# A change to a kernel

A Trainium2 kernel in raw Bass. Each change is traced through the code before it is run; then its result is given, and at the end why.

## The inputs

From the reference program:

~~~python
D_MODEL = 1024
BATCH = 1
SEQ = 512
DEPTH = 2
DEC_BATCH = 8
DEC_SEQ = 4
PAST_LEN = 4096
PAGE_SIZE = 128
N_MIXERS = 2
N_MLA_LAYERS = (DEPTH + 1) // 2
N_SWA_LAYERS = DEPTH // 2
RMS_EPS = 1e-6
ROPE_THETA = 10000.0
Q_BLOCK = 128
MLA_HEADS = 8
Q_LORA = 384
KV_LORA = 256
QK_NOPE = 128
QK_ROPE = 64
V_HEAD = 128
MLA_ROW = KV_LORA + QK_ROPE
MLA_SCALE = 1.0 / math.sqrt(QK_NOPE + QK_ROPE)
SWA_HEADS = 16
SWA_KV_HEADS = 4
SWA_GROUP = SWA_HEADS // SWA_KV_HEADS
SWA_HEAD_DIM = 64
WINDOW = 128
SWA_SCALE = 1.0 / math.sqrt(SWA_HEAD_DIM)
N_GROUPS = 4
EXPERTS_PER_GROUP = 8
N_EXPERTS = N_GROUPS * EXPERTS_PER_GROUP
TOP_K_IN_GROUP = 2
D_FF_EXPERT = 512
MOE_BLOCK = 128
kernel_name = 'hybrid_mla_swa_hmoe_step'
~~~

The reference program's inputs, by name, type and shape:

~~~text
x_prompt: float32 [1, 512, 1024]
x_sample: float32 [8, 4, 1024]
cache_mla: float32 [1, 320, 128, 320]
cache_swa_kv: float32 [1, 8, 128, 2, 4, 64]
page_table: int32 [8, 32]
norm_mix: float32 [2, 1024]
norm_ffn: float32 [2, 1024]
norm_final: float32 [1024]
mla_w_a: float32 [1, 1024, 704]
mla_q_norm: float32 [1, 384]
mla_wq_b: float32 [1, 384, 1536]
mla_kv_norm: float32 [1, 256]
mla_wkv_b: float32 [1, 256, 2048]
mla_wo: float32 [1, 1024, 1024]
swa_wqkv: float32 [1, 1024, 1536]
swa_bqkv: float32 [1, 1536]
swa_sinks: float32 [1, 16]
swa_wo: float32 [1, 1024, 1024]
swa_bo: float32 [1, 1024]
moe_w_group: float32 [2, 1024, 4]
moe_b_group: float32 [2, 4]
moe_w_expert: float32 [2, 1024, 32]
moe_b_expert: float32 [2, 32]
moe_w_gate: float32 [2, 32, 1024, 512]
moe_w_up: float32 [2, 32, 1024, 512]
moe_w_down: float32 [2, 32, 512, 1024]
~~~

## The kernel

This version passes the check below. Parts that the changes do not touch are left out, as marked.

~~~python
from contextlib import ExitStack
import concourse.bass as bass
from concourse import mybir
F32 = mybir.dt.float32
I32 = mybir.dt.int32
U32 = mybir.dt.uint32
# ... lines 7 to 12 stand in the diff
SEQ, NB, NT = 512, 8, 4
NS = NB * NT
PT = SEQ // P
TILES = PT + 1
TOK = SEQ + NS
QL, CL, DR = 384, 256, 64
ROW = CL + DR
# ... lines 20 to 25 stand in the diff
PIECES, BY_ACT, BY_DVE = 9, 4, 5
AT_STEP = ((0, 1), (2,), (3,), (4,), (5,), (6,), (7,), (8,))
SH, SKV, SD = 16, 4, 64
# ... lines 29 to 31 left out
SWA_SCALE = 1.0 / SD ** 0.5
QKV = (SH + 2 * SKV) * SD
NE, NG, EG = 32, 4, 8
FF = 512
# ... lines 36 to 41 left out
NEG = -1e30
# ... lines 43 to 49 left out
DMA = 16
# ... lines 51 to 61 left out
EVENTS = {
    "pool": "moe_done z_clear bo_added",
    "vector": """x_pad meansq h_ready hTb a_ms rows_ready cT_ready kv_dve qr_ready
# ... lines 65 to 78 stand in the diff
    "qkr_ready": ("kv_dve", BY_DVE * PAIRS),
    "wk_ev": ("qr_ready", PAIRS),
    "wscore_ev": ("pT_m_ready", UNITS),
    "wp_norm": ("o_m_ready", UNITS),
# ... lines 83 to 109 left out
TRANSFERS = {
    "pool": """gain_in consts_in xn_out0 xn_out1 gathered0 gathered1 scattered0 scattered1 late_pages0 late_pages1
        mlaconst_in swaconst_in""",
    "sync": """x_first_in x_in w_a_in w_a_late_in wqp_in wkp_in pages0 pages1 wkvb_in wo_in rows_out gu0_in gu1_in gu2_in
        d0_in d1_in d2_in wqkv_in wo_w_in y_out0 y_out1 state_out windows_out cacheb_in ptab_in rw_in
        ybuf0 ybuf1 ybuf2""",
}
POOLS = TRANSFERS["pool"].split()
# ... lines 118 to 127 stand in the diff
    return slice(start, start + size) if isinstance(start, int) else bass.ds(start, size)
def rows_of(T):
    return NS if isinstance(T, int) and T == PT else P
class Arena:
    def __init__(self, mem, start, end):
        self.mem, self.at, self.end = mem, start, end
    def take(self, *shape, dt=F32):
        n = 1
        for size in shape:
            n *= size
        v = self.mem[:, self.at:self.at + n]
        self.at += n
        assert self.at <= self.end, (self.at, self.end)
        if dt is not F32:
            v = v.bitcast(dt)
        if len(shape) == 2:
            v = v.rearrange("p (a b) -> p a b", a=shape[0])
        elif len(shape) == 3:
            v = v.rearrange("p (a b c) -> p a b c", a=shape[0], b=shape[1])
        elif len(shape) == 4:
            v = v.rearrange("p (a b c d) -> p a b c d", a=shape[0], b=shape[1], c=shape[2])
        return v
def build(nc, a, o):
    with ExitStack() as ctx:
        WORDS = 53120
        mem = ctx.enter_context(nc.sbuf_tensor("mem", [P, WORDS], F32))
        ps = ctx.enter_context(nc.psum_tensor("ps", [P, 8, 512], F32))
        sig = {}
# ... lines 156 to 161 left out
        for name, (base, _) in LATER.items():
            sig[name] = sig[base]
        def happened(name, k):
            return k + AHEAD + (LATER[name][1] if name in LATER else 0)
        def landed(name, k):
            base, before = LATER.get(name, (name, 0))
            return (k + before if base in POOLS else k + before + AHEAD) * DMA
# ... lines 169 to 181 left out
        ident = keep.take(P)
        before = keep.take(P)
# ... lines 184 to 194 left out
        gain = keep.take(D)
# ... lines 196 to 207 left out
        rest = keep.at
        slot_at = [rest, rest + 3 * KD * FF, WORDS - 3 * KD * FF]
        wgt = [[mem[:, at + n * KD * FF:at + (n + 1) * KD * FF] for n in range(3)] for at in slot_at]
        work = rest + 6 * KD * FF
# ... lines 212 to 214 left out
        pages = [m.take(PAGES, ROW) for _ in range(2)]
# ... lines 216 to 221 left out
        cqT = m.take(3, TOK)
        cT = m.take(2, TOK)
        krT = [m.take(TOK) for _ in range(2)]
        m.at = max(m.at, work)
# ... lines 226 to 231 left out
        kvgain = m.take(CL)
        rt = m.take(4, DR // 2)
        causal = m.take(SEQ)
        ams = m.take(8)
        qnS = m.take(H, NS)
# ... lines 237 to 280 stand in the diff
        jstart = r.take(LIST)
        shift = r.take(TILES)
        onehot = [r.take(TILES, BLK) for _ in range(2)]
        fetch_at = [r.take(1, dt=I32) for _ in range(2)]
        store_at = [r.take(1, dt=I32) for _ in range(2)]
# ... lines 286 to 295 left out
        r.at = moe_end - 96 - P
# ... lines 297 to 309 left out
        for at in te_from:
            choice = Arena(mem, at, at + 2 * KD * BLK)
            te_both.append([choice.take(TILES, NE) for _ in range(5)])
        pages_flat = [mem[:, rest + n * PAGES * ROW:rest + (n + 1) * PAGES * ROW] for n in range(2)]
# ... lines 314 to 362 left out
        def _(sp):
# ... lines 364 to 375 left out
            wkv = a["mla_wkv_b"][0].rearrange("(k p) n -> p k n", p=P)
            def rows_out(T):
                sp.wait_ge(sig["rows_ready"], happened("rows_ready", T + 1))
                n = rows_of(T)
                dst = (o["mla_rows_sample"][0].rearrange("b t c -> (b t) c") if n == NS
                       else o["mla_rows_prompt"][0, 0][cols(T * P, P), :])
                sp.dma_start(dst, rowbuf[0:n, :]).then_inc(sig["rows_out"], DMA)
            def load_pages(b):
# ... lines 384 to 386 left out
                for n, j in enumerate(mine):
# ... lines 388 to 391 left out
                    sp.dma_start(pages[b % 2][:, j, :], a["cache_mla"][0][bass.ds(at[n], 1)].rearrange("a p c -> p (a c)")
                                 ).then_inc(sig[f"pages{b % 2}" if n < 8 else f"third_pages{b % 2}"], DMA)
            def load_pair(j):
                sp.wait_ge(sig["q_mm"], happened("q_mm", PIECES * j - 2))
                for hh in range(2):
                    head = (2 * j + hh) * (DN + DR)
                    sp.dma_start(wqp[:, :, hh * DN:(hh + 1) * DN], wq[:, :, head:head + DN]).then_inc(sig["wqp_in"], DMA)
                    sp.dma_start(wqp[:, :, 2 * DN + hh * DR:2 * DN + (hh + 1) * DR], wq[:, :, head + DN:head + DN + DR]
                                 ).then_inc(sig["wqp_in"], DMA)
                sp.wait_ge(sig["q_mm"], happened("q_mm", PIECES * j))
                sp.dma_start(wkp, wkv[:, :, j * 4 * DN:(j + 1) * 4 * DN]).then_inc(sig["wkp_in"], DMA)
# ... lines 403 to 409 left out
            with sp.Fori(0, PT) as T:
                rows_out(T)
# ... lines 412 to 425 stand in the diff
                    for n, kind in enumerate(("gate", "up")):
# ... lines 427 to 437 left out
                    sp.wait_ge(sig["wlong_mm"], happened("wlong_mm", 3 * PT + 1))
# ... lines 439 to 444 stand in the diff
                down(0, 2)
# ... lines 446 to 508 left out
            for T in range(TILES):
                sp.wait_ge(sig["y_ready"], happened("y_ready", T + 1))
                n = rows_of(T)
                dst = o["y_prompt"][0][T * P:(T + 1) * P, :] if T < PT else o["y_sample"].rearrange("b t d -> (b t) d")
# ... lines 513 to 518 left out
        def _(g):
# ... lines 520 to 529 left out
            def load_pages(b, par, first):
                with g.Fori(first, PAGES) as j:
                    page = g.value_load(ptab[0:1, bass.ds(b * PAGES + j, 1)], min_val=0, max_val=PHYS - 1)
                    g.dma_start(pages_flat[par][:, bass.ds(j * ROW, ROW)],
                                a["cache_mla"][0][bass.ds(page, 1)].rearrange("a p c -> p (a c)")
                                ).then_inc(sig[f"late_pages{par}"], DMA)
# ... lines 536 to 539 left out
            g.wait_ge(sig["oT_act"], happened("oT_act", H))
            g.dma_start(smask, a["c_smask"]).then_inc(sig["mlaconst_in"], DMA)
            g.dma_start(sel32, a["c_sel32"]).then_inc(sig["mlaconst_in"], DMA)
            for b in range(2, NB):
# ... lines 544 to 546 left out
                for n, j in enumerate(mine):
                    if n == 0:
                        g.wait_ge(sig["page_mm"], happened("page_mm", 3 * (b - 2) + 2))
                    if n == 8:
                        g.wait_ge(sig["pv_mm"], happened("pv_mm", b - 1))
                    g.dma_start(pages[b % 2][:, j, :], a["cache_mla"][0][bass.ds(at[n], 1)].rearrange("a p c -> p (a c)")
                                ).then_inc(sig[f"late_pages{b % 2}" if n < 8 else f"fourth_pages{b % 2}"], DMA)
            def experts(L):
# ... lines 555 to 562 left out
                    g.wait_ge(sig["swaconst_in"], landed("swaconst_in", 2))
# ... lines 564 to 569 stand in the diff
                    n = rows_of(T)
                    g.dma_start(rows_in[T * P:T * P + n, :], h_r[L][T][0:n, :]).then_inc(sig[f"xn_out{T % 2}"], DMA)
                if L:
                    g.wait_ge(sig["h_ready"], happened("h_ready", NORMED[3] + TILES))
                    g.dma_start(gain, row(a["norm_final"])).then_inc(sig["gain_in"], DMA)
# ... lines 575 to 579 left out
                def fetch(q, b):
# ... lines 581 to 585 left out
                    g.indirect_dma_start(out=xe[b][0:BLK, :], out_offset=None, in_=rows_in,
                                         in_offset=bass.IndirectOffsetOnAxis(ap=fetch_at[b][0:BLK, 0:1].bitcast(U32), axis=0),
                                         bounds_check=TOK - 1, oob_is_err=False).then_inc(sig[f"gathered{b}"], DMA)
                def store(e, b):
# ... lines 590 to 593 left out
                    g.indirect_dma_start(out=rows_back, out_offset=bass.IndirectOffsetOnAxis(ap=store_at[b][0:BLK, 0:1].bitcast(U32), axis=0),
                                         in_=ye[b][0:BLK, :], in_offset=None,
                                         bounds_check=2 * TOK - 1, oob_is_err=False).then_inc(sig[f"scattered{b}"], DMA)
# ... lines 597 to 644 left out
        def _(act):
            start_counts(act, "scalar")
            def copy(out, in_):
                return act.activation(out, in_, ACT.Copy)
# ... lines 649 to 676 left out
            def late_half(T):
# ... lines 678 to 680 left out
                for k in range(KD // 2, KD):
                    last = act.activation(hT_m[T % 2][:, k, 0:n], ps[:, 1, (k - 4) * P:(k - 4) * P + n], ACT.Copy,
                                          scale=gainT_m[:, k:k + 1])
# ... lines 684 to 721 left out
            def piece(j, n):
# ... lines 723 to 730 left out
                if n == 5:
                    copy(qn[j % 2][0], ps[:, 7, :]).then_inc(sig["q_act"], 1)
                if n == 7:
                    copy(v_m[j % 2][:, 0:2, :], ps[:, 7, :].rearrange("p (t n) -> p t n", t=2)).then_inc(sig["q_act"], 1)
            def exponentials(u):
                nk = (u % PT + 1) * P
                act.wait_ge(sig["nm_ready"], happened("nm_ready", u + 1))
                act.activation(p_m[u % 2][:, 0:nk], p_m[u % 2][:, 0:nk], ACT.Exp, bias=soft[u % 2][:, 0:1],
                               scale=-1.0, accum_out=soft[u % 2][:, 2:3])
                act.drain().then_inc(sig["p_ready"], 1)
            def weights_T_m(u):
                qi = u % PT
                act.wait_ge(sig["pT_mm"], happened("pT_mm", u + 1))
                act.wait_ge(sig["o_mm"], happened("o_mm", u - 1))
                copy(pT_m[u % 2][:, 0:qi + 1, :], ps[:, 2 + u % 2, 0:(qi + 1) * P].rearrange("p (t n) -> p t n", t=qi + 1)
                     ).then_inc(sig["pT_m_ready"], 1)
            def head_out(hh):
                act.wait_ge(sig["o_mm"], happened("o_mm", PT * (hh + 1)))
                copy(oT[:, hh, 0:SEQ], ps[:, 4 + hh % 2, :]).then_inc(sig["oT_act"], 1)
# ... lines 750 to 762 left out
            head_out(H - 1)
            for n in range(0, 4, 2):
                act.wait_ge(sig["wuk_mm"], happened("wuk_mm", n + 1))
# ... lines 766 to 809 stand in the diff
            act.drain().then_inc(sig["p_s_ready"], 1)
            weights_T(NB - 1)
            values(NB - 1)
            def experts(L):
# ... lines 814 to 830 left out
                act.activation(tg[1], tg[0], ACT.Exp).then_inc(sig["gexp_ready"], 1)
                act.wait_ge(sig["esub_ready"], happened("esub_ready", L + 1))
                act.activation(t5[5], t5[4], ACT.Exp).then_inc(sig["eexp_ready"], 1)
                def rows_T(q, b):
                    act.wait_ge(sig["xt_mm"], happened("xt_mm", (NE + 1) * L + q + 1))
                    copy(xeT[b], ps[:, 5, :].rearrange("p (k t) -> p k t", k=KD)).then_inc(sig["xeT_ready"], 1)
                act.wait_ge(sig["first_mm"], happened("first_mm", MADE * L + 1))
                copy(sg[0:BLK, :], ps[0:BLK, 5, :]).then_inc(sig["first_act"], 1)
# ... lines 839 to 889 left out
            def window(q):
                T, n = q // SUNITS, P if q < SUNITS else 2 * P
                act.wait_ge(sig["wscore_ev"], happened("wscore_ev", q + 1))
                for c in range(2):
                    act.activation(sw[q % 2][:, c, 0:n], sw[q % 2][:, c, 0:n], ACT.Exp, bias=mw[q % 2][:, c:c + 1],
                                   scale=-1.0, accum_out=mw[q % 2][:, 4 + c:5 + c])
                act.activation(mw[q % 2][:, 6:8], mw[q % 2][:, 6:8], ACT.Exp)
                act.drain().then_inc(sig["wexp"], 1)
            def weights_T(q):
                act.wait_ge(sig["wpT_mm"], happened("wpT_mm", q + 1))
                act.wait_ge(sig["wpv_mm"], happened("wpv_mm", q - 1))
                if q < SUNITS:
                    copy(pT_w[q % 2][:, 0:4:2], ps[:, 2, :].rearrange("p (n t) -> p n t", n=4)[:, 0:4:2]
                         ).then_inc(sig["wpT_ev"], 1)
                else:
                    copy(pT_w[q % 2], ps[:, 2, :].rearrange("p (n t) -> p n t", n=4)).then_inc(sig["wpT_ev"], 1)
            def out_T(m):
                T, half_ = divmod(m, 2)
# ... lines 908 to 963 left out
            for T in range(TILES):
# ... lines 965 to 967 left out
                else:
                    act.wait_ge(sig["sum_mm"], happened("sum_mm", T // 2 + 1))
                    act.activation(ye[0].rearrange("p (n c) -> p n c", n=2), ps[:, 6 * (T // 2):6 * (T // 2) + 2, :], ACT.Square,
                                   accum_out=sumsq[:, T:T + 1])
# ... lines 972 to 975 left out
        def _(v):
# ... lines 977 to 1043 left out
            v.wait_ge(sig["mlaconst_in"], landed("mlaconst_in", 8))
            for T in range(TILES):
                if T:
                    latent_T(T - 1)
                if T + 2 < TILES:
# ... lines 1049 to 1054 stand in the diff
                v.wait_ge(sig["q_mm"], happened("q_mm", PIECES * j + n + 1))
                if n == 1:
                    v.tensor_copy(qnS[:, 2 * j:2 * j + 2, :], ps[:, 7, 0:2 * NS].rearrange("p (h t) -> p h t", h=2))
                    v.tensor_copy(qraw[:, SEQ:], ps[:, 7, 2 * NS:3 * NS])
# ... lines 1059 to 1074 left out
            def largest_m(u):
# ... lines 1076 to 1078 left out
                v.tensor_tensor_reduce(out=p_m[u % 2][:, 0:nk], in0=ps[:, u % 2, 0:nk], in1=causal[:, SEQ - nk:],
                                       scale=-MLA_SCALE, scalar=3e38, op0=ALU.add, op1=ALU.min, accum_out=soft[u % 2][:, 0:1])
# ... lines 1081 to 1092 left out
            for u in range(UNITS):
# ... lines 1094 to 1097 left out
                if j + 1 < PAIRS:
                    for n in AT_STEP[q]:
                        piece(j + 1, n)
                if u == UNITS - 8:
                    v.wait_ge(sig["rw_in"], landed("rw_in", 6))
# ... lines 1103 to 1146 stand in the diff
                at, g = slice(b % 4 * NS, (b % 4 + 1) * NS), b // 4
                v.tensor_tensor(sn[0:NS, b, :], ps[at, 7, CL + g * NS:CL + (g + 1) * NS], smask[at, b, :], ALU.add)
# ... lines 1149 to 1167 stand in the diff
            v.drain()
            v.tensor_reduce(mt[0:NS], mg[0:NS].rearrange("p g b -> p b g"), X, ALU.max)
# ... lines 1170 to 1176 stand in the diff
            for G in range(4):
                v.tensor_copy(lg_s[0:NS, G], l_s[G * NS:(G + 1) * NS, :])
            v.drain()
            v.tensor_tensor(lg_s[0:NS, 0], lg_s[0:NS, 0], ln_s[0:NS], ALU.add)
# ... lines 1181 to 1194 left out
            def add_out(n_):
                T = LAST_FIRST[n_]
                n = rows_of(T)
                if n_ < PT:
# ... lines 1199 to 1205 stand in the diff
                    if n_ == PT:
                        v.wait_ge(sig["wo_mm"], happened("wo_mm", n_ + 1 + c))
# ... lines 1208 to 1238 left out
            v.wait_ge(sig["oc_mm"], happened("oc_mm", 1))
# ... lines 1240 to 1489 left out
            def turn(T, out):
# ... lines 1491 to 1493 left out
                dst = qkr[0:n].rearrange("p (h c r) -> p h c r", h=heads, c=2)
# ... lines 1495 to 1523 left out
            def scores(q):
                u, n = q % SUNITS, P if q < SUNITS else 2 * P
                v.wait_ge(sig["wscore_mm"], happened("wscore_mm", q + 1))
                v.wait_ge(sig["wpT_mm"], happened("wpT_mm", q - 1))
                for c in range(2):
                    v.tensor_tensor_reduce(out=sw[q % 2][:, c, 0:n], in0=ps[:, c, 0:n], in1=mask[:, 2 * P - n:],
                                           scale=-SWA_SCALE, scalar=negs[:, 2 * u + c:2 * u + c + 1],
                                           op0=ALU.add, op1=ALU.min, accum_out=mw[q % 2][:, c:c + 1])
                v.drain()
                v.tensor_tensor(mw[q % 2][:, 6:8], sinks[:, 2 * u:2 * u + 2], mw[q % 2][:, 0:2], ALU.add)
                v.drain().then_inc(sig["wscore_ev"], 1)
# ... lines 1535 to 1736 left out
        def _(pe):
            start_counts(pe, "tensor")
            def mm(out, lhsT, rhs, start, stop):
                return pe.matmul(out, lhsT, rhs, start=start, stop=stop)
            def flip(out, in_):
                n, at = in_.shape[0], in_.start_partition()
                return pe.transpose(out, in_, ident[at:at + n, at:at + n])
# ... lines 1744 to 1791 left out
            def piece(j, n):
                bank, par = 6 + n % 2, j % 2
# ... lines 1794 to 1821 left out
                if n in (7, 8):
# ... lines 1823 to 1826 left out
                    values = wkp.rearrange("p k (h c n) -> p k h c n", h=2, c=2)
# ... lines 1828 to 1833 left out
            def scores_m(u):
                j, hh, qi = u // (2 * PT), u // PT % 2, u % PT
# ... lines 1836 to 1842 left out
                mm(ps[:, u % 2, 0:nk], qr[j % 2][:, qi * P:nk], krT[hh][:, 0:nk], False, True).then_inc(sig["s_mm"], 1)
# ... lines 1844 to 1849 left out
            def values_m(u):
                j, hh, qi = u // (2 * PT), u // PT % 2, u % PT
# ... lines 1852 to 1860 left out
                last.then_inc(sig["o_mm"], 1)
# ... lines 1862 to 1864 left out
            for u in range(UNITS):
# ... lines 1866 to 1868 left out
                if j + 1 < PAIRS:
# ... lines 1870 to 1872 left out
                    values_m(u - 1)
# ... lines 1874 to 1884 stand in the diff
            for k in range(2):
                for hh in range(H):
                    last = mm(ps[:, 4 + k, hh * NS:(hh + 1) * NS], wukT[:, hh, k, :], qnS[:, hh, :], True, True)
# ... lines 1888 to 1956 stand in the diff
                    mm(ps[:, 7, CL + g * NS:CL + (g + 1) * NS], qlat[:, k, 4 * g:4 * g + 4, :].rearrange("p b q -> p (b q)"),
                       cT[:, k, SEQ:], k == 0, False)
# ... lines 1959 to 1978 stand in the diff
                T = LAST_FIRST[n_]
                n = rows_of(T)
                pe.wait_ge(sig["wo_added"], happened("wo_added", n_ - 1))
                for c, k in ([(c, k) for k in range(H) for c in range(2)] if n == NS else
                             [(c, k) for c in range(c0, c1) for k in range(k0, k1)]):
# ... lines 1984 to 2011 left out
                    last = mm(ps[:, 0, (k * NB + b) * NS:(k * NB + b + 1) * NS], o_s[:, b, k * P:(k + 1) * P], selW[:, b, :], True, True)
# ... lines 2013 to 2021 stand in the diff
            pe.wait_ge(sig["oTs_ready"], happened("oTs_ready", 1))
# ... lines 2023 to 2039 left out
            def experts(L):
# ... lines 2041 to 2088 left out
                for T in range(TILES):
                    for c in range(2):
                        rows = xt(T).rearrange("p (f k) -> p f k", k=KD)[:, :, 4 * c:4 * c + 4]
# ... lines 2092 to 2121 left out
                def turns(i, r):
                    e, b, _, _ = place(i, r)
# ... lines 2124 to 2257 left out
            def scores(q):
                T, u = divmod(q, SUNITS)
                lo = max(T - 1, 0) * P
                if u == 0:
                    pe.wait_ge(sig["wk_ev"], happened("wk_ev", T + 1))
                if u % 4 == 0:
                    pe.wait_ge(sig["wq_ev"], happened("wq_ev", 2 * T + u // 4 + 1))
                pe.wait_ge(sig["wscore_ev"], happened("wscore_ev", q))
                for c in range(2):
                    last = mm(ps[:, c, 0:(T + 1) * P - lo], qT_w[T % 2][c * SD:(c + 1) * SD, u, :],
                              kT_w[c * SD:(c + 1) * SD, u // 2, lo:(T + 1) * P], True, True)
                last.then_inc(sig["wscore_mm"], 1)
            def weights_T(q):
                pe.wait_ge(sig["wpT_ev"], happened("wpT_ev", q))
                for c in range(2):
                    pe.wait_ge(sig["wp_norm"], happened("wp_norm", 2 * q + c + 1))
                    for past in range(1 if q < SUNITS else 2):
                        last = flip(ps[:, 2, (2 * c + past) * P:(2 * c + past + 1) * P], sw[q % 2][:, c, past * P:(past + 1) * P])
                last.then_inc(sig["wpT_mm"], 1)
            def values(q):
                T, u = divmod(q, SUNITS)
                pe.wait_ge(sig["wpT_ev"], happened("wpT_ev", q + 1))
                pe.wait_ge(sig["wlong_ev"], happened("wlong_ev", 3 * T + 1))
                if u % 4 == 0:
                    pe.wait_ge(sig["woT_ev"], happened("woT_ev", q // 4))
                spans = [T] if T == 0 else [T - 1, T]
                for i, t in enumerate(spans):
                    for c in range(2):
                        last = mm(ps[c * SD:(c + 1) * SD, 3, u % 4 * P:(u % 4 + 1) * P], vb[:, t, u // 2 * SD:(u // 2 + 1) * SD],
                                  pT_w[q % 2][:, 2 * c + i, :], i == 0, i == len(spans) - 1)
                last.then_inc(sig["wpv_mm"], 1)
# ... lines 2289 to 2435 left out
        np.eye(P, dtype=f), (r[:, None] < r[None, :]).astype(f), np.ones((P, P), f), col(np.arange(BLK)),
        col(np.arange(NE)), col(np.arange(NE) - 1024), col(BLK * np.arange(1, MORE + 1)), r[:, None].astype(f),
        (tok - FAR).astype(f), (2 * tok - FAR).astype(f), (tok < TOK).astype(f)], axis=1)
    at = np.arange(TOK)
# ... lines 2440 to 2474 left out
~~~

## The check

Each version is built for the chip and then run in the instruction-level simulator with its race detector on. The run must end, and the outputs must be finite and agree with the reference within bounds. A version can fail by a data race, a semaphore race, a deadlock, NaN or inf, wrong values, a read of memory that it has not written, or a refusal by the build. The simulator fills memory that was never written with NaN and refuses most reads of bytes that still belong to an earlier tile.

## Change 1, to the kernel above

~~~diff
--- before.py
+++ after.py
@@ -7,6 +7,7 @@
 ALU = mybir.AluOpType
 ACT = mybir.ActivationFunctionType
 X = mybir.AxisListType.X
+XY = mybir.AxisListType.XY
 P = 128
 D = 1024
 KD = D // P
@@ -20,6 +21,7 @@
 H, DN = 8, 128
 PAIRS = H // 2
 PAGES = 32
+HALF, QUARTER = PAGES // 2, PAGES // 4
 PHYS = 320
 MLA_SCALE = 1.0 / (DN + DR) ** 0.5
 UNITS = H * PT
@@ -65,14 +67,14 @@
         nm_ready o_m_ready wuk_dve qlat_ready nms_ready
         olat_ready oTs_ready wo_added lg_ready gsub_ready esub_ready sel_ready nb_ready
         list_ready lst_ready onehot_ready idx_ready hid_ready hidT_ready y1_ready y_added diag_ready
-        tp_ev3 tp_ev5 tp_ev6 y_ready zs_ready zp_ready zo_ready""",
+        keysT_ready qrep_dve y_ready zs_ready zp_ready zo_ready""",
     "scalar": """sumsq_ready root_ready hTa a_sq a_root cqT_ready q_act kv_act p_ready pT_m_ready oT_act
         wuk_act p_s_ready o_s_ready gexp_ready eexp_ready silu_ready y0_ready xeT_ready
-        tp_ev2 tp_ev4 zpT_act""",
+        qrep_act pT_s_ready pTn_ready zpT_act""",
     "tensor": """hT_mm a_mm rowsT_mm q_mm swap_mm s_mm pT_mm o_mm oT_mm wuk_mm qlat_mm
         qk_mm new_mm pv_mm oc_mm oTs_mm wo_mm lg_mm rank_mm pre_mm
         listrow_mm idx_mm gu_mm ht_mm d_mm xt_mm
-        tp_mm2 tp_mm3 tp_mm4 tp_mm5 tp_mm6""",
+        qrep_mm pT_s_mm pTn_mm""",
 }
 LATER = {
     "wlong_ev": ("nm_ready", UNITS),
@@ -118,10 +120,6 @@
 MORE_EVENTS = """more_marks more_idx_mm more_idx_cv more_xt_mm more_xeT more_gu_mm more_silu more_hid more_ht_mm
     more_hidT more_d_mm more_y0 more_y1 more_done"""
 MORE_TRANSFERS = "more_weights more_gather0 more_gather1 more_scatter0 more_scatter1"
-def keys_at(b, t):
-    return 4 * b + t + max(0, b - (t < 2))
-def weights_at(b):
-    return 4 * (b + 1) + 2 + b if b < NB - 1 else 4 * NB + b
 def slot_of(L, e):
     return (e + 2 if L else 2 - e) % SLOTS
 def cols(start, size):
@@ -237,44 +235,50 @@
         qrS = m.take(PAIRS, NS)
         swap = m.take(P)
         ptab = m.take(NB * PAGES, dt=I32)
+        samples_from = m.at
+        def pair_buffers():
+            return m.take(SEQ), [m.take(SEQ) for _ in range(2)], [m.take(SEQ) for _ in range(2)], m.take(PT, 2 * DN)
+        qsw = m.take(TOK)
+        even_pair = pair_buffers()
         cosT = m.take(TOK)
         sinT = m.take(TOK)
-        pair_from = m.at
         wqp = m.take(3, 2 * (DN + DR))
         wkp = m.take(2, 4 * DN)
         qraw = m.take(TOK)
+        units_from = m.at
         p_m = [m.take(SEQ) for _ in range(2)]
         pT_m = [m.take(PT, P) for _ in range(2)]
         soft = [m.take(4) for _ in range(2)]
-        def pair_buffers():
-            return m.take(SEQ), [m.take(SEQ) for _ in range(2)], [m.take(SEQ) for _ in range(2)], m.take(PT, 2 * DN)
         odd_pair = pair_buffers()
-        qsw = m.take(TOK)
-        even_pair = pair_buffers()
         qr, qn, kn, v_m = zip(even_pair, odd_pair)
         cqjunk = p_m[0][:, 0:QL]
-        s = Arena(mem, pair_from - 2 * TOK, WORDS)
-        kT_both = [s.take(5 * 4 * P) for _ in range(2)]
-        kT = [q.rearrange("p (n g c) -> p n g c", n=5, g=2) for q in kT_both]
-        wukT = kT_both[1][:, 0:H * 2 * P].rearrange("p (h k c) -> p h k c", h=H, k=2)
-        p_s = s.take(8 * P)
+        s = Arena(mem, samples_from, units_from)
+        keysT = [s.take(HALF * ROW)]
+        wuk = mem[:, s.at:s.at + 2 * H * DN].rearrange("p (k h n) -> p k h n", k=2, h=H)
+        qrep = s.take(ROW // 32, NB, NS)
+        qmix = s.take(NB, NS)
+        s = Arena(mem, units_from, WORDS)
+        keysT.append(s.take(HALF * ROW))
+        wukT = keysT[1][:, 0:H * 2 * P].rearrange("p (h k c) -> p h k c", h=H, k=2)
+        wuv = keysT[1][:, 0:2 * H * DN].rearrange("p (k h n) -> p k h n", k=2, h=H)
         pT_s = cqT.rearrange("p k t -> p (k t)")[:, 0:8 * P].rearrange("p (n c) -> p n c", n=8)
+        qlat = cqT.rearrange("p k t -> p (k t)")[:, 8 * P:8 * P + 2 * NB * NS].rearrange("p (k b q) -> p k b q", k=2, b=NB)
+        p_s = gain
+        s = Arena(mem, rest + 2 * PAGES * ROW + 3 * TOK, work)
         o_s = s.take(NB, CL)
-        qlat = cqT.rearrange("p k t -> p (k t)")[:, 8 * P:8 * P + 2 * NB * NS].rearrange("p (k b q) -> p k b q", k=2, b=NB)
-        qmix, qodd1, qodd2 = (s.take(NB, NS) for _ in range(3))
+        s.at = rest + 2 * PAGES * ROW + 7 * TOK
         sel32 = s.take(NS)
+        pTn = s.take(NS)
+        mn, m_s, nm_s, l_s, l2_s, ln_s, w_s = (s.take(NB) for _ in range(7))
+        mg, lg_s, dg = (s.take(4, NB) for _ in range(3))
+        mt, lt_s = (s.take(NB) for _ in range(2))
         over = Arena(mem, cq_at, cq_at + 2 * QL + CL + 2 * DR + QL)
         olatT = over.take(2, H, NS)
+        pick = olatT.rearrange("p k h t -> p (k h t)").rearrange("p (j r) -> p j r", j=4)
         smask = over.take(NB, NS)
         selW = over.take(NB, NS)
         sn = over.take(NB, NS)
         pn = over.take(NB, NS)
-        pTn = s.take(NS)
-        mn, m_s, m2_s, nm_s, l_s, l2_s, ln_s, w_s = (s.take(NB) for _ in range(8))
-        mg, lg_s, dg = (s.take(4, NB) for _ in range(3))
-        mt, lt_s = (s.take(NB) for _ in range(2))
-        assert s.at <= WORDS - 2 * 2 * H * DN and qsw.shape[1] == TOK
-        wkvb = Arena(mem, WORDS - 2 * 2 * H * DN, WORDS).take(2, 2 * H * DN)
         r = Arena(mem, work, moe_end)
         rankm = r.take(TILES, FETCHES)
         code = r.take(2, TILES, FETCHES)
@@ -412,14 +416,19 @@
             rows_out(PT)
             for j in range(1, PAIRS):
                 load_pair(j)
+            wkv_heads = wkv.rearrange("p k (h c n) -> p k h c n", h=H, c=2)
             sp.wait_ge(sig["qr_ready"], happened("qr_ready", PAIRS))
-            sp.wait_ge(sig["o_mm"], happened("o_mm", UNITS - 2 * PT))
-            sp.dma_start(wkvb, wkv).then_inc(sig["wkvb_in"], DMA)
+            sp.wait_ge(sig["q_mm"], happened("q_mm", PIECES * PAIRS))
+            for k in range(2):
+                sp.dma_start(wuk[:, k], wkv_heads[:, k, :, 0, :]).then_inc(sig["wkvb_in"], DMA)
             sp.wait_ge(sig["ptab_in"], landed("ptab_in", 1))
             for b in range(2, NB):
                 load_pages(b)
             sp.wait_ge(sig["pv_mm"], happened("pv_mm", NB - 1))
             sp.dma_start(wo_m, a["mla_wo"][0].rearrange("(k p) n -> p k n", p=P)).then_inc(sig["wo_in"], DMA)
+            sp.wait_ge(sig["qk_mm"], happened("qk_mm", 2 * NB))
+            for k in range(2):
+                sp.dma_start(wuv[:, k], wkv_heads[:, k, :, 1, :]).then_inc(sig["wkvb_in"], DMA)
             def experts(L):
                 start_more(sp, L, "weights")
                 def gate_up(e, s):
@@ -439,6 +448,7 @@
                 else:
                     sp.wait_ge(sig["pv_mm"], happened("pv_mm", NB))
                     gate_up(1, 1)
+                    sp.wait_ge(sig["oc_mm"], happened("oc_mm", 1))
                     down(1, 1)
                     sp.wait_ge(sig["oTs_mm"], happened("oTs_mm", 1))
                 gate_up(0, 2)
@@ -564,6 +574,8 @@
                 g.dma_start(rbias[L][:, 0:NG], row(a["moe_b_group"][L])).then_inc(sig["scattered0"], DMA)
                 g.dma_start(rbias[L][:, NG:], row(a["moe_b_expert"][L])).then_inc(sig["scattered1"], DMA)
                 g.wait_ge(sig["h_ready"], happened("h_ready", NORMED[2 * L + 1]))
+                if L == 0:
+                    g.wait_ge(sig["pT_s_mm"], happened("pT_s_mm", 2 * NB))
                 g.dma_start(gain, row(a["norm_ffn"][L])).then_inc(sig["gain_in"], DMA)
                 for n_, T in enumerate(LAST_FIRST):
                     g.wait_ge(sig["h_ready"], happened("h_ready", NORMED[2 * L + 1] + n_ + 1))
@@ -766,44 +778,41 @@
                 copy(wukT[:, 2 * n:2 * n + 2], ps[:, n, :].rearrange("p (h k c) -> p h k c", h=2, k=2)
                      ).then_inc(sig["wuk_act"], 1)
             act.wait_ge(sig["qlat_mm"], happened("qlat_mm", 1))
-            for dst, at in ((qlat[:, 1], slice(0, P)), (qodd1[DR:P], slice(0, DR)), (qodd2[0:DR], slice(DR, P))):
-                copy(dst.rearrange("p b (h t) -> p b h t", h=H),
-                     ps[at, 5, 0:H * NS].rearrange("p (h b t) -> p b h t", h=H, b=NB))
+            copy(qlat[:, 1].rearrange("p b (h t) -> p b h t", h=H),
+                 ps[:, 5, 0:H * NS].rearrange("p (h b t) -> p b h t", h=H, b=NB))
             act.drain().then_inc(sig["wuk_act"], 1)
-            def keys_T(b, t):
-                at = keys_at(b, t)
-                act.wait_ge(sig["qk_mm"], happened("qk_mm", 4 * b + t - 1))
-                for bank, n in ((2, 0), (4, 1), (6, 2)):
-                    count = 4 * b + t if bank == 4 else at
-                    act.wait_ge(sig[f"tp_mm{bank}"], happened(f"tp_mm{bank}", count + 1))
-                    copy(kT[t % 2][:, n], ps[:, bank, :].rearrange("p (g c) -> p g c", g=2)).then_inc(sig[f"tp_ev{bank}"], 1)
+            for n in range(0, 5, 2):
+                act.wait_ge(sig["qrep_mm"], happened("qrep_mm", n + 1))
+                copy(qrep[:, 2 * n:2 * n + 2], ps[:, n, :].rearrange("p (j b q) -> p j b q", j=2, b=NB)
+                     ).then_inc(sig["qrep_act"], 1)
             def weigh(b):
                 act.wait_ge(sig["nms_ready"], happened("nms_ready", b + 1))
-                act.activation(p_s[:, 0:4 * P], ps[:, 0, :], ACT.Exp, bias=nm_s[:, b:b + 1],
-                               scale=MLA_SCALE, accum_out=l_s[:, b:b + 1])
-                act.drain().then_inc(sig["p_s_ready"], 1)
-                act.activation(p_s[:, 4 * P:], ps[:, 1, :], ACT.Exp, bias=nm_s[:, b:b + 1],
-                               scale=MLA_SCALE, accum_out=l2_s[:, b:b + 1])
+                by_group = p_s.rearrange("p (m i k) -> p i m k", m=8, i=4)
+                for half_, total in ((0, l_s), (1, l2_s)):
+                    c0 = half_ * P
+                    act.activation(by_group[:, :, 4 * half_:4 * half_ + 4, :],
+                                   ps[:, 0:4, c0:c0 + P].rearrange("p i (m k) -> p i m k", m=4), ACT.Exp,
+                                   bias=nm_s[:, b:b + 1], scale=MLA_SCALE, accum_out=total[:, b:b + 1])
+                    if half_ == 0:
+                        act.drain().then_inc(sig["p_s_ready"], 1)
                 act.activation(pn[0:NS, b, :], sn[0:NS, b, :], ACT.Exp, bias=nm_s[0:NS, b:b + 1],
                                scale=MLA_SCALE, accum_out=ln_s[0:NS, b:b + 1])
                 act.drain().then_inc(sig["p_s_ready"], 1)
             def weights_T(b):
-                act.wait_ge(sig["tp_mm2"], happened("tp_mm2", weights_at(b) + 1))
                 act.wait_ge(sig["pv_mm"], happened("pv_mm", b))
-                copy(pT_s[:, 0:4], ps[:, 2, :].rearrange("p (n c) -> p n c", n=4)).then_inc(sig["tp_ev2"], 1)
+                for half_ in range(2):
+                    act.wait_ge(sig["pT_s_mm"], happened("pT_s_mm", 2 * b + half_ + 1))
+                    copy(pT_s[:, 4 * half_:4 * half_ + 4], ps[:, 4 + half_, :].rearrange("p (n c) -> p n c", n=4)
+                         ).then_inc(sig["pT_s_ready"], 1)
+                act.wait_ge(sig["pTn_mm"], happened("pTn_mm", b + 1))
+                copy(pTn[0:NS, :], ps[0:NS, 6, 0:NS]).then_inc(sig["pTn_ready"], 1)
             def values(b):
                 act.wait_ge(sig["pv_mm"], happened("pv_mm", b + 1))
                 copy(o_s[:, b, :], ps[:, 7, 0:CL]).then_inc(sig["o_s_ready"], 1)
-            for b in range(NB):
-                keys_T(b, 0)
-                if b:
-                    weigh(b - 1)
-                keys_T(b, 1)
-                if b:
-                    weights_T(b - 1)
-                    values(b - 1)
-                keys_T(b, 2)
-                keys_T(b, 3)
+            for b in range(NB - 1):
+                weigh(b)
+                weights_T(b)
+                values(b)
             weigh(NB - 1)
             act.wait_ge(sig["nms_ready"], happened("nms_ready", NB + 1))
             act.activation(dg[0:NS], dg[0:NS], ACT.Exp, scale=MLA_SCALE)
@@ -1049,6 +1058,8 @@
                     early_half(T + 2)
                 latent(T)
             latent_T(PT)
+            v.tensor_copy(pick.rearrange("p j (i r) -> p j i r", i=4),
+                          ident.rearrange("p (j r) -> p j r", j=4).unsqueeze(2).broadcast_to([P, 4, 4, 32]))
             def piece(j, n):
                 if n not in (1, 2, 4, 6, 8):
                     return
@@ -1103,44 +1114,43 @@
                     for L in range(2):
                         v.tensor_tensor(rw[L], rw[L], gainT_ffn[:, L].unsqueeze(2).broadcast_to([P, KD, NG + NE]), ALU.mult)
                     v.drain()
+            def keys_T(b, n):
+                if b < 2 and n == 0:
+                    v.wait_ge(sig[f"late_pages{b % 2}"], landed(f"late_pages{b % 2}", PAGES))
+                if b >= 2:
+                    name, before_ = (("pages", 0), ("late_pages", PAGES), ("third_pages", 0), ("fourth_pages", 0))[n]
+                    v.wait_ge(sig[f"{name}{b % 2}"], landed(f"{name}{b % 2}", before_ + QUARTER * (b // 2)))
+                if n % 2 == 0:
+                    v.wait_ge(sig["qk_mm"], happened("qk_mm", max(2 * (b - 1) + n // 2 + 1, 0)))
+                v.transpose(keysT[n // 2][:, n % 2 * QUARTER * ROW:(n % 2 + 1) * QUARTER * ROW],
+                            pages_flat[b % 2][:, n * QUARTER * ROW:(n + 1) * QUARTER * ROW]).then_inc(sig["keysT_ready"], 1)
+            def largest(b):
+                v.wait_ge(sig["qk_mm"], happened("qk_mm", 2 * b + 2))
+                v.tensor_reduce(m_s[:, b:b + 1], ps[:, 0:4, 0:2 * P], XY, ALU.max)
+                v.drain()
+                v.tensor_scalar(nm_s[:, b:b + 1], m_s[:, b:b + 1], mn[:, b:b + 1], -MLA_SCALE, ALU.max, ALU.mult
+                                ).then_inc(sig["nms_ready"], 1)
+            v.memset(mn, NEG)
+            v.wait_ge(sig["o_mm"], happened("o_mm", UNITS - 2 * PT))
+            keys_T(0, 0)
+            keys_T(0, 1)
             for n in range(1, 4, 2):
                 v.wait_ge(sig["wuk_mm"], happened("wuk_mm", n + 1))
                 v.tensor_copy(wukT[:, 2 * n:2 * n + 2], ps[:, n, :].rearrange("p (h k c) -> p h k c", h=2, k=2)
                               ).then_inc(sig["wuk_dve"], 1)
+            for c in range(2):
+                v.tensor_copy(qmix[0:DR].rearrange("p b (j c t) -> p c j b t", c=2, t=NT)[:, c],
+                              qrS[c * DR:(c + 1) * DR].rearrange("p j (b t) -> p j b t", b=NB))
             v.wait_ge(sig["qlat_mm"], happened("qlat_mm", 1))
-            for dst, at in ((qlat[:, 0], slice(0, P)), (qmix[DR:P], slice(0, DR)), (qodd1[0:DR], slice(DR, P))):
-                v.tensor_copy(dst.rearrange("p b (h t) -> p b h t", h=H),
-                              ps[at, 4, 0:H * NS].rearrange("p (h b t) -> p b h t", h=H, b=NB))
-            for c in range(2):
-                for dst in (qmix[0:DR], qodd2[DR:P]):
-                    v.tensor_copy(dst.rearrange("p b (j c t) -> p c j b t", c=2, t=NT)[:, c],
-                                  qrS[c * DR:(c + 1) * DR].rearrange("p j (b t) -> p j b t", b=NB))
+            v.tensor_copy(qlat[:, 0].rearrange("p b (h t) -> p b h t", h=H),
+                          ps[:, 4, 0:H * NS].rearrange("p (h b t) -> p b h t", h=H, b=NB))
             v.drain().then_inc(sig["qlat_ready"], 1)
-            def keys_T(b, t):
-                at = keys_at(b, t)
-                v.wait_ge(sig["qk_mm"], happened("qk_mm", 4 * b + t - 1))
-                for bank, n in ((3, 3), (5, 4)):
-                    count = 4 * b + t if bank == 5 else at
-                    v.wait_ge(sig[f"tp_mm{bank}"], happened(f"tp_mm{bank}", count + 1))
-                    v.tensor_copy(kT[t % 2][:, n], ps[:, bank, :].rearrange("p (g c) -> p g c", g=2)).then_inc(sig[f"tp_ev{bank}"], 1)
-            def largest_so_far(b):
-                v.wait_ge(sig["qk_mm"], happened("qk_mm", 4 * b + 2))
-                v.reduce_max(m_s[:, b:b + 1], ps[:, 0, :], X)
-                v.drain()
-                v.tensor_tensor(m_s[0:NS, b:b + 1], m_s[0:NS, b:b + 1], mn[0:NS, b:b + 1], ALU.max)
-            def largest(b):
-                v.wait_ge(sig["qk_mm"], happened("qk_mm", 4 * (b + 1)))
-                v.reduce_max(m2_s[:, b:b + 1], ps[:, 1, :], X)
-                v.drain()
-                v.tensor_scalar(nm_s[:, b:b + 1], m2_s[:, b:b + 1], m_s[:, b:b + 1], -MLA_SCALE, ALU.max, ALU.mult
-                                ).then_inc(sig["nms_ready"], 1)
-            def weights_T(b):
-                v.wait_ge(sig["tp_mm3"], happened("tp_mm3", weights_at(b) + 1))
-                v.wait_ge(sig["pv_mm"], happened("pv_mm", b))
-                v.tensor_copy(pT_s[:, 4:8], ps[:, 3, :].rearrange("p (n c) -> p n c", n=4)).then_inc(sig["tp_ev3"], 1)
-                v.wait_ge(sig["tp_mm6"], happened("tp_mm6", weights_at(b) + 1))
-                v.tensor_copy(pTn[0:NS, :], ps[0:NS, 6, 0:NS]).then_inc(sig["tp_ev6"], 1)
-            keys_T(0, 0)
+            keys_T(0, 2)
+            for n in range(1, 5, 2):
+                v.wait_ge(sig["qrep_mm"], happened("qrep_mm", n + 1))
+                v.tensor_copy(qrep[:, 2 * n:2 * n + 2], ps[:, n, :].rearrange("p (j b q) -> p j b q", j=2, b=NB)
+                              ).then_inc(sig["qrep_dve"], 1)
+            keys_T(0, 3)
             v.wait_ge(sig["new_mm"], happened("new_mm", 1))
             v.wait_ge(sig["mlaconst_in"], landed("mlaconst_in", 10))
             for b in range(NB):
@@ -1149,19 +1159,14 @@
             v.drain()
             v.tensor_reduce(mn[0:NS], sn[0:NS], X, ALU.max)
             v.drain()
-            for b in range(NB):
-                if b:
-                    keys_T(b, 0)
-                    largest(b - 1)
-                keys_T(b, 1)
-                if b:
-                    weights_T(b - 1)
-                keys_T(b, 2)
-                keys_T(b, 3)
-                largest_so_far(b)
+            for b in range(1, NB):
+                keys_T(b, 0)
+                largest(b - 1)
+                for n in range(1, 4):
+                    keys_T(b, n)
             largest(NB - 1)
             v.drain()
-            v.tensor_tensor(m_s, m_s, m2_s, ALU.max)
+            v.tensor_tensor(m_s, m_s, mn, ALU.max)
             v.drain()
             for G in range(4):
                 v.tensor_copy(mg[0:NS, G], m_s[G * NS:(G + 1) * NS, :])
@@ -1170,7 +1175,6 @@
             v.drain()
             v.tensor_tensor(dg[0:NS], mg[0:NS], mt[0:NS].unsqueeze(1).broadcast_to([NS, 4, NB]), ALU.subtract)
             v.drain().then_inc(sig["nms_ready"], 1)
-            weights_T(NB - 1)
             v.wait_ge(sig["p_s_ready"], happened("p_s_ready", 2 * NB + 1))
             v.tensor_tensor(l_s, l_s, l2_s, ALU.add)
             v.drain()
@@ -1199,7 +1203,7 @@
                     v.wait_ge(sig["wo_mm"], happened("wo_mm", n_ + 1))
                 out = [ps[0:n, 2 + 2 * (n_ % 2) + c, :] for c in range(2)]
                 if n == NS:
-                    out[1] = kT_both[0][0:n, 0:FF]
+                    out[1] = keysT[0][0:n, 0:FF]
                     v.tensor_copy(out[1], ps[n:2 * n, 2 + 2 * (n_ % 2) + 1, :])
                     v.drain()
                 for c in range(2):
@@ -1874,11 +1878,11 @@
                 weights_T_m(u)
             values_m(UNITS - 1)
             pe.wait_ge(sig["oT_act"], happened("oT_act", H))
-            pe.wait_ge(sig["wkvb_in"], landed("wkvb_in", 1))
+            pe.wait_ge(sig["wkvb_in"], landed("wkvb_in", 2))
             for n in range(4):
                 for i in range(4):
                     hh, k = 2 * n + i // 2, i % 2
-                    last = flip(ps[:, n, i * P:(i + 1) * P], wkvb[:, k, 2 * hh * DN:(2 * hh + 1) * DN])
+                    last = flip(ps[:, n, i * P:(i + 1) * P], wuk[:, k, hh, :])
                 last.then_inc(sig["wuk_mm"], 1)
             pe.wait_ge(sig["wuk_act"], happened("wuk_act", 2))
             pe.wait_ge(sig["wuk_dve"], happened("wuk_dve", 2))
@@ -1888,69 +1892,46 @@
             last.then_inc(sig["qlat_mm"], 1)
             pe.wait_ge(sig["qlat_ready"], happened("qlat_ready", 1))
             pe.wait_ge(sig["wuk_act"], happened("wuk_act", 3))
-            pe.wait_ge(sig["mlaconst_in"], landed("mlaconst_in", 10))
-            def keys_T(b, t):
-                at = keys_at(b, t)
-                if b < 2 and t == 0:
-                    pe.wait_ge(sig[f"late_pages{b % 2}"], landed(f"late_pages{b % 2}", PAGES))
-                if b >= 2 and t == 0:
-                    pe.wait_ge(sig[f"pages{b % 2}"], landed(f"pages{b % 2}", 8 * (b // 2)))
-                if b >= 2 and t == 1:
-                    pe.wait_ge(sig[f"late_pages{b % 2}"], landed(f"late_pages{b % 2}", PAGES + 8 * (b // 2)))
-                if b >= 2 and t == 2:
-                    pe.wait_ge(sig[f"third_pages{b % 2}"], landed(f"third_pages{b % 2}", 8 * (b // 2)))
-                if b >= 2 and t == 3:
-                    pe.wait_ge(sig[f"fourth_pages{b % 2}"], landed(f"fourth_pages{b % 2}", 8 * (b // 2)))
-                for bank, c0 in ((2, 0), (3, CL + P), (4, P), (5, 2 * CL), (6, CL)):
-                    pe.wait_ge(sig[f"tp_ev{bank}"], happened(f"tp_ev{bank}", 4 * b + t if bank in (4, 5) else at))
-                    for m_ in range(4):
-                        c = (8 * t + 2 * m_) * ROW + c0
-                        last = flip(ps[:, bank, m_ * P:(m_ + 1) * P], pages_flat[b % 2][:, c:c + P])
-                    last.then_inc(sig[f"tp_mm{bank}"], 1)
-            def scores(b, t):
-                at, n = keys_at(b, t), 4 * b + t
-                if t == 0:
-                    pe.wait_ge(sig["p_s_ready"], happened("p_s_ready", max(2 * b - 1, 0)))
-                pe.wait_ge(sig["tp_ev2"], happened("tp_ev2", at + 1))
-                pe.wait_ge(sig["tp_ev3"], happened("tp_ev3", at + 1))
-                for k in range(3):
-                    if k == 1:
-                        pe.wait_ge(sig["tp_ev4"], happened("tp_ev4", n + 1))
-                        pe.wait_ge(sig["tp_ev5"], happened("tp_ev5", n + 1))
-                    if k == 2:
-                        pe.wait_ge(sig["tp_ev6"], happened("tp_ev6", at + 1))
-                    for G in range(4):
-                        odd, rows = G // 2, slice(0, P)
-                        if k == 2:
-                            rows = slice(odd * DR, (odd + 1) * DR)
-                        q = qmix if k == 2 else (qodd1, qodd2)[k] if odd else qlat[:, k]
-                        n_ = 2 if k == 2 else 3 * odd + k
-                        last = mm(ps[G * NS:(G + 1) * NS, t // 2, t % 2 * 2 * P:(t % 2 + 1) * 2 * P],
-                                  q[rows, b, :], kT[t % 2][rows, n_, G % 2, :], k == 0, k == 2)
+            for j in range(ROW // 32):
+                rows, q = (slice(0, P), qlat[:, j // 4]) if j < 8 else (slice(0, DR), qmix[0:DR])
+                last = mm(ps[:, j // 2, j % 2 * NB * NS:(j % 2 + 1) * NB * NS], pick[rows, j % 4, :], q.rearrange("p b q -> p (b q)"), True, True)
+                if j % 2:
+                    last.then_inc(sig["qrep_mm"], 1)
+            def scores(b, half_):
+                if half_ == 0:
+                    pe.wait_ge(sig["p_s_ready"], happened("p_s_ready", 2 * b))
+                pe.wait_ge(sig["keysT_ready"], happened("keysT_ready", 4 * b + 2 * half_ + 2))
+                blocks = keysT[half_].rearrange("p (m g c) -> p m g c", m=4, g=4)
+                c0 = half_ * P
+                for j in range(ROW // 32):
+                    for i in range(4):
+                        rows = slice(32 * i, 32 * (i + 1))
+                        for g in range(4):
+                            last = mm(ps[g * NS:(g + 1) * NS, i, c0:c0 + P].rearrange("p (m k) -> p m k", m=4),
+                                      qrep[rows, j, b, :], blocks[rows, :, g, 32 * j:32 * (j + 1)], j == 0, j == ROW // 32 - 1)
                 last.then_inc(sig["qk_mm"], 1)
             def weights_T(b):
-                at = weights_at(b)
                 for half_ in range(2):
                     pe.wait_ge(sig["p_s_ready"], happened("p_s_ready", 2 * b + 1 + half_))
-                    pe.wait_ge(sig[f"tp_ev{2 + half_}"], happened(f"tp_ev{2 + half_}", at))
+                    pe.wait_ge(sig["pT_s_ready"], happened("pT_s_ready", max(2 * b - 1 + half_, 0)))
                     for i in range(4):
-                        last = flip(ps[:, 2 + half_, i * P:(i + 1) * P], p_s[:, (4 * half_ + i) * P:(4 * half_ + i + 1) * P])
-                    last.then_inc(sig[f"tp_mm{2 + half_}"], 1)
-                pe.wait_ge(sig["tp_ev6"], happened("tp_ev6", at))
-                flip(ps[0:NS, 6, 0:NS], pn[0:NS, b, :]).then_inc(sig["tp_mm6"], 1)
+                        last = flip(ps[:, 4 + half_, i * P:(i + 1) * P], p_s[:, (4 * half_ + i) * P:(4 * half_ + i + 1) * P])
+                    last.then_inc(sig["pT_s_mm"], 1)
+                pe.wait_ge(sig["pTn_ready"], happened("pTn_ready", b))
+                flip(ps[0:NS, 6, 0:NS], pn[0:NS, b, :]).then_inc(sig["pTn_mm"], 1)
             def values(b):
-                page, at = pages[b % 2], weights_at(b)
+                page = pages[b % 2]
                 pe.wait_ge(sig["o_s_ready"], happened("o_s_ready", b))
-                pe.wait_ge(sig["tp_ev2"], happened("tp_ev2", at + 1))
+                pe.wait_ge(sig["pT_s_ready"], happened("pT_s_ready", 2 * b + 1))
                 for i in range(8):
                     if i == 4:
-                        pe.wait_ge(sig["tp_ev3"], happened("tp_ev3", at + 1))
+                        pe.wait_ge(sig["pT_s_ready"], happened("pT_s_ready", 2 * b + 2))
                     for G in range(4):
                         last = mm(ps[G * NS:(G + 1) * NS, 7, 0:CL], pT_s[:, i, G * NS:(G + 1) * NS],
-                                  page[:, 8 * (i // 2) + 4 * (G % 2) + 2 * (i % 2) + G // 2, 0:CL], i == 0, i == 7 and G > 0)
+                                  page[:, 4 * i + G, 0:CL], i == 0, i == 7 and G > 0)
                     if i in (1, 3, 5):
                         last.then_inc(sig["page_mm"], 1)
-                pe.wait_ge(sig["tp_ev6"], happened("tp_ev6", at + 1))
+                pe.wait_ge(sig["pTn_ready"], happened("pTn_ready", b + 1))
                 mm(ps[0:NS, 7, 0:CL], pTn[0:NS, :], rowbuf[0:NS, 0:CL], False, True).then_inc(sig["pv_mm"], 1)
             for g in range(2):
                 for k in range(2):
@@ -1959,20 +1940,14 @@
                 last = mm(ps[:, 7, CL + g * NS:CL + (g + 1) * NS], qmix[0:DR, 4 * g:4 * g + 4, :].rearrange("p b q -> p (b q)"),
                           krT[0][0:DR, SEQ:], False, True)
             last.then_inc(sig["new_mm"], 1)
+            pe.wait_ge(sig["qrep_act"], happened("qrep_act", 3))
+            pe.wait_ge(sig["qrep_dve"], happened("qrep_dve", 2))
             for b in range(NB):
-                keys_T(b, 0)
-                if b:
-                    scores(b - 1, 3)
-                keys_T(b, 1)
-                scores(b, 0)
                 if b:
                     weights_T(b - 1)
                     values(b - 1)
-                keys_T(b, 2)
+                scores(b, 0)
                 scores(b, 1)
-                keys_T(b, 3)
-                scores(b, 2)
-            scores(NB - 1, 3)
             weights_T(NB - 1)
             values(NB - 1)
             def project_out(n_, c0=0, c1=2, k0=0, k1=H):
@@ -2013,9 +1988,10 @@
             last.then_inc(sig["oc_mm"], 1)
             project_out(1)
             pe.wait_ge(sig["olat_ready"], happened("olat_ready", 1))
+            pe.wait_ge(sig["wkvb_in"], landed("wkvb_in", 4))
             for hh in range(H):
                 for k in range(2):
-                    last = mm(ps[:, 1, hh * NS:(hh + 1) * NS], wkvb[:, k, (2 * hh + 1) * DN:(2 * hh + 2) * DN], olatT[:, k, hh, :],
+                    last = mm(ps[:, 1, hh * NS:(hh + 1) * NS], wuv[:, k, hh, :], olatT[:, k, hh, :],
                               k == 0, k == 1)
             last.then_inc(sig["oTs_mm"], 1)
             project_out(2)
~~~

### Trace

1. Hunks in order.
- `XY`, `HALF = 16`, `QUARTER = 8` are added.
- Ten `tp_*` semaphores go. Eight arrive: `keysT_ready`, `qrep_dve`, `qrep_act`, `pT_s_ready`, `pTn_ready`, `qrep_mm`, `pT_s_mm`, `pTn_mm`.
- `keys_at` and `weights_at` go.
- Layout: `keysT[0]`, `wuk`/`qrep` and `qmix` over pair buffers; `keysT[1]`, `wukT`, `wuv` at `units_from`; `o_s` and the statistics under `work`; `p_s = gain`; `pick` over `olatT`.
- SP: `wuk` in two DMAs, `wuv` in two; `down(1, 1)` waits on `oc_mm`.
- Pool: the gain reload waits on `pT_s_mm`.
- ACT: qrep copies, `weigh`, `weights_T`.
- DVE: `pick`, 32x32 transposes, `largest`, and the temporary in `keysT[0]`.
- PE: `wuk` flips, `pick` products, 32-row scores, page order, `wuv`.

2. Space from `samples_from`, in words: `qsw` 544, `even_pair` 512+1024+1024+1024 = 3584 (4128), `cosT` 4672, `sinT` 5216, `wqp` 6368, `wkp` 7392, `qraw` 7936 = `units_from`. Overlay: `keysT[0]` 0..5120, `wuk` 5120..7168, `qrep` 5120..7680, `qmix` 7680..7936. It fits exactly. `keysT[1]` needs 5120 where the unit buffers take 1024+1024+8+3584 = 5640.

3. Statistics. The offset `3 * TOK` puts `o_s` (2048) over `cT` and `krT` (4*544 = 2176), if `cqT` follows the pages; lines 216 to 221 are left out. At 20480+3808 = 24288 the small tiles take 32+32+56+96+16 = 232, giving 24520, below 24576. Does `o_s` destroy a live `cT`? ACT writes it after `pv_mm` 1. PE issued the `new_mm` products, the last printed readers of `cT` and `krT`, earlier, and matmuls complete in order. Closed.

4. First transposes. `keys_T(0,0)` and `(0,1)` write 0..5120 after `o_mm` 24. Pair 2, the last even pair, is units 16 to 23; pair 3 uses `odd_pair`. `cosT` and `sinT` serve pieces that DVE has already executed in its unit loop. The wait values are `max(-1, 0)` for n=0 and 0 for n=2. Closed as far as printed.

5. `wuk` lands on the tail of `sinT`, on `wqp` and on part of `wkp`. SP waits `qr_ready` 4 and `q_mm` 36, so the rotations have signalled and PE has finished all pieces. `qrep` then overwrites `wuk`, but `qrep_mm` follows all sixteen flips on PE. `qmix` covers dead `qraw` and is written after `wuk_mm` 4.

6. `wukT` shares `keysT[1][0:2048]`. Can `keys_T(0,2)` overwrite it early? It stands after `v.wait_ge(sig["qlat_mm"], ...1)`, the last reader. Closed.

7. Is `pick` written while `cq` is read? It lands after `latent_T(PT)` on the former latent rows. The PE readers are in left-out lines, as are the waits in `latent_T`; this stays unproved. Later, `smask` begins 512 words in, and `pick` is exactly 4*128 = 512, so it survives until the products. `olatT` is written only at the end.

8. Algebra. `pick[p, j, 32i+r] = ident[p, 32j+r]`, so strip i of `qrep[:, j]` holds feature 32j+r. For j=8, 9, `pick[0:64, 0 or 1]` takes the 64 rope rows. The Trainium skill's VectorE page says DVE transposes 32x32 blocks independently: strip i of block j then holds feature 32j+r against key 32i+k. With `(m g c)`, the page is 16*half+4m+g. Scores lie at partition 32g+q, bank i, column 128*half+32m+k.

9. `by_group` has column 128m+32i+k, so chunk m is the 128 keys of page 4m+g. `values` reads `page[:, 4 * i + G]`, which matches. ACT's input and output are both [128,4,4,32]. The two halves sum into `l_s` and `l2_s`, added later.

10. PSUM flags and tiles. Might different row tiles write one bank? Row strip i always writes bank i, and column strip g its own quadrant. The Trainium skill's PSUM page makes `first_mm` clear bits of one bank x quadrant and keep the data; half 0 is finished before half 1 starts. Each (i, g) group has its own region within a half. K=32 at starts 0/32/64/96 is allowed by its TensorE page. Closed.

11. Bank handovers. Products use banks 0..4, five increments; ACT drains 0, 2, 4 and DVE 1, 3. Banks 0..3 were released by `wuk_act` 2 and `wuk_dve` 2, bank 4 by `qlat_ready`. Before scores PE waits `qrep_act` 3 and `qrep_dve` 2. `scores(b,0)` waits `p_s_ready` 2b: 0, 2, ..., 14, so ACT has read the previous banks; DVE read them before `nms_ready`. `largest` waits for both halves.

12. Weights. For b=0 the `pT_s_ready` waits are 0, 0; for b=1 they are 1, 2; for b=7, 13, 14. ACT waits `pT_s_mm` 2b+1, 2b+2, reaching 16, and `pv_mm` b before replacing `pT_s` and `pTn`. `p_s` is rewritten for b+1 only after `scores(b+1)`, which PE issues after `weights_T(b)`. `p_s_ready` ends at 17, which DVE awaits.

13. Gain. Pool's reload waits `pT_s_mm` 16, the last flip of `p_s`. Pool's page loads precede it, so no cycle forms. Other gain readers are in left-out lines.

14. Pages. For b=2 DVE waits on 8, 32+8, 8, 8 under the same names and counts as the removed PE waits. Loads of b wait on `page_mm` of b-2, the last quarter on `pv_mm` b-1; `values` still reads pages 0..7 in i=0,1, then 8..15, and so on. Does DVE block itself? `largest(b-2)` stands in iteration b-1, before `keys_T(b,0)`, so `values(b-2)` can run. At b=7, `values(5)` needs `largest(5)`, issued in iteration 6. PE needs no page wait of its own: `keysT_ready` 4b+4 follows DVE's waits.

15. `keysT` reuse: `keys_T(1,0)` waits `qk_mm` 1 and `keys_T(1,2)` waits 2; `keys_T(7,2)` waits 14. Right. Other left-out users of `qk_mm` or `wkvb_in` cannot be checked.

16. `wuv` lands after `qk_mm` 16, the last read of `keysT[1]`, and PE waits for four DMAs. SP issues it before the experts, and `oc_mm` does not depend on SP's new wait. Expert 1's gate/up slots end at rest+20480, within the pages; its down slot holds `o_s` and waits for `oc_mm`. The slot 2 load waits `oTs_mm`, after `wuv`. `keysT[0][0:512]` ends at or below WORDS-13576+512, under slot 2's WORDS-12288.

17. Maximum. `mn` is filled with NEG on all partitions, then rows 0..31 are replaced before `largest(0)`. `m_s` is later joined with `mn`, matching `nm_s`. The removed PE wait on `mlaconst_in` guarded no printed PE read; DVE keeps its own wait.

18. Banks afterwards: `project_out` uses 2..5, freed by `p_s_ready` 16 and `pT_s_ready` 16. No printed fault remains. The riskiest new access is `pick` over the latent rows, whose closing wait would be inside `latent_T(PT)`; next is `keysT[0]`, closed by `o_mm` 24. The forecast is a pass, with residual risk in left-out lines and in the builder's acceptance of the wide fp32 transpose.

Verdict before the run: it passes the check (chance of passing: 77 in 100).

### Result

The version passed the check. It also gave the right result on a Trainium2 chip.

## Why change 1 passed

A near version failed with a data race:

~~~text
PsumBankConflict: PSUM bank conflict (core 0): DVE READ(ps) and the earlier PE WRITE(ps) both use PSUM bank 0, partitions 0-31, and nothing orders them: the earlier instruction is PE instruction #727 and engine DVE is only synchronized with PE instructions through #710.
Prior Instruction I-8008 :  PE Matmult out=[dt.float32@ps_set+128:[[4096, 32], [1, 128]]] in=[dt.float32@mem_set+47452:[[53120, 32], [1280, 4], [1, 32]], dt.float32@mem_set+44860:[[53120, 32], [1, 32]]] start_tensor_calc=False stop_tensor_calc=False tile_size=(32, 32) tile_position=(0, 0) 
[cut]
~~~

From that version to this one (the hunks that bear on the fault; 2 others are left out):

~~~diff
--- before.py
+++ after.py
@@ -1125,17 +1125,11 @@
                 v.transpose(keysT[n // 2][:, n % 2 * QUARTER * ROW:(n % 2 + 1) * QUARTER * ROW],
                             pages_flat[b % 2][:, n * QUARTER * ROW:(n + 1) * QUARTER * ROW]).then_inc(sig["keysT_ready"], 1)
-            def largest_so_far(b):
-                c0 = b % 2 * 2 * P
-                v.wait_ge(sig["qk_mm"], happened("qk_mm", 2 * b + 1))
-                v.tensor_reduce(m_s[:, b:b + 1], ps[:, 0:4, c0:c0 + P], XY, ALU.max)
-                v.drain()
-                v.tensor_tensor(m_s[0:NS, b:b + 1], m_s[0:NS, b:b + 1], mn[0:NS, b:b + 1], ALU.max)
             def largest(b):
-                c0 = b % 2 * 2 * P + P
                 v.wait_ge(sig["qk_mm"], happened("qk_mm", 2 * b + 2))
-                v.tensor_reduce(m2_s[:, b:b + 1], ps[:, 0:4, c0:c0 + P], XY, ALU.max)
-                v.drain()
-                v.tensor_scalar(nm_s[:, b:b + 1], m2_s[:, b:b + 1], m_s[:, b:b + 1], -MLA_SCALE, ALU.max, ALU.mult
+                v.tensor_reduce(m_s[:, b:b + 1], ps[:, 0:4, 0:2 * P], XY, ALU.max)
+                v.drain()
+                v.tensor_scalar(nm_s[:, b:b + 1], m_s[:, b:b + 1], mn[:, b:b + 1], -MLA_SCALE, ALU.max, ALU.mult
                                 ).then_inc(sig["nms_ready"], 1)
+            v.memset(mn, NEG)
             v.wait_ge(sig["o_mm"], happened("o_mm", UNITS - 2 * PT))
             keys_T(0, 0)
@@ -1166,5 +1160,4 @@
             v.tensor_reduce(mn[0:NS], sn[0:NS], X, ALU.max)
             v.drain()
-            largest_so_far(0)
             for b in range(1, NB):
                 keys_T(b, 0)
@@ -1172,8 +1165,7 @@
                 for n in range(1, 4):
                     keys_T(b, n)
-                largest_so_far(b)
             largest(NB - 1)
             v.drain()
-            v.tensor_tensor(m_s, m_s, m2_s, ALU.max)
+            v.tensor_tensor(m_s, m_s, mn, ALU.max)
             v.drain()
             for G in range(4):
@@ -1908,8 +1900,8 @@
             def scores(b, half_):
                 if half_ == 0:
-                    pe.wait_ge(sig["p_s_ready"], happened("p_s_ready", max(2 * (b - 1), 0)))
+                    pe.wait_ge(sig["p_s_ready"], happened("p_s_ready", 2 * b))
                 pe.wait_ge(sig["keysT_ready"], happened("keysT_ready", 4 * b + 2 * half_ + 2))
                 blocks = keysT[half_].rearrange("p (m g c) -> p m g c", m=4, g=4)
-                c0 = b % 2 * 2 * P + half_ * P
+                c0 = half_ * P
                 for j in range(ROW // 32):
                     for i in range(4):
~~~

The risky place is PSUM banks 0 to 3. `scores(b, 0)` writes columns 0 to 127 and `scores(b, 1)` columns 128 to 255 of the same banks and quadrants. The deciding rule is the Trainium skill's PSUM page: two engines must not overlap in one bank and quadrant, even at disjoint columns. Here `v.wait_ge(sig["qk_mm"], happened("qk_mm", 2 * b + 2))` holds the only maximum until both halves are finished. `happened("p_s_ready", 2 * b)` holds the next batch's writes until ACT has read this one; ACT waited for `nms_ready`, hence for DVE's read.

The near version had `largest_so_far`, which waited only for `2 * b + 1` and read while PE went on to half 1. The message fits: the output starts at column 128, and #727 is 17 past #710. With #710 as the last product of half 0, #727 is the 17th of half 1: j=1, i=0, g=0. Its key operand at 47452 puts `keysT[1]` at 47420 and so `qrep` at 44604 under this version's layout; 44860 is then j=1, b=0. The DVE read is thus likely `largest_so_far(0)`; the message names only the PE instruction. That version's wait in `scores`, `2 * (b - 1)`, would not by itself hold the next batch's writes until `largest` has read. In the loop printed for the passing version, `weights_T(b - 1)` already waits for `p_s_ready` 2b before `scores(b, 0)`. It was not run as a separate failure.

The trace in hindsight. The forecast was right. Step 11 decided it: `scores(b,0)` waits `p_s_ready` 2b, and "`largest` waits for both halves". It did not say that a read after half 0 would collide although the columns differ, which is what the near run shows. Steps 3, 7, 13 and 15 rested partly on left-out lines: the place of `cqT`, the waits in `latent_T`, other gain readers, other users of the reused counters. The pass settles these for the simulator, along with the build's acceptance of the wide fp32 transpose named in step 18. The right result on the chip supports the 32x32 block reading in step 8, but one correct run does not prove every ordering.

To carry over. When scores are split into column halves of one PSUM bank and another engine reads a maximum, check that its wait covers the last write to that bank and quadrant, and that the next batch's first write waits for every reader.
